# A change to a kernel

A Trainium2 kernel in Tile. Each change is traced through the code before it is run; then its result is given, and at the end why.

## The inputs

From the reference program:

~~~python
D_MODEL = 1024
BATCH = 1
SEQ = 512
DEPTH = 1
CHUNK = 64
Q_BLOCK = 128
N_MEM = 256
EPS = 1e-6
SSD_HEADS = 16
SSD_HEAD_DIM = 64
SSD_D_INNER = SSD_HEADS * SSD_HEAD_DIM
SSD_GROUPS = 4
SSD_STATE = 128
SSD_CONV = 4
SSD_XBC = SSD_D_INNER + 2 * SSD_GROUPS * SSD_STATE
MLA_HEADS = 16
MLA_Q_RANK = 384
MLA_KV_RANK = 256
MLA_NOPE = 64
MLA_ROPE = 32
MLA_V = 64
ROPE_THETA = 10000.0
MIX_WIDTH = SSD_D_INNER + MLA_HEADS * MLA_V
IN_SSD = SSD_D_INNER + SSD_XBC + SSD_HEADS
IN_MLA = MLA_Q_RANK + MLA_KV_RANK + MLA_ROPE
IN_WIDTH = IN_SSD + IN_MLA
MEM_HEADS = 4
MEM_HEAD_DIM = D_MODEL // MEM_HEADS
D_FF = 2816
FFN_CONV = 3
kernel_name = "hybrid_ssd_mla_memory_convffn_block"
~~~

The reference program's inputs, by name, type and shape:

~~~text
x: float32 [1, 512, 1024]
mem: float32 [1, 256, 1024]
positions: int32 [1, 512]
norm_mix_w: float32 [1, 1024]
w_in: float32 [1, 1024, 3760]
ssd_conv_w: float32 [1, 4, 2048]
ssd_conv_b: float32 [1, 2048]
ssd_dt_bias: float32 [1, 16]
ssd_a_log: float32 [1, 16]
ssd_d: float32 [1, 16]
ssd_norm_w: float32 [1, 1024]
mla_q_norm_w: float32 [1, 384]
mla_w_q_up: float32 [1, 384, 1536]
mla_kv_norm_w: float32 [1, 256]
mla_w_kv_up: float32 [1, 256, 2048]
w_out: float32 [1, 2048, 1024]
norm_memx_w: float32 [1, 1024]
norm_mem_w: float32 [1, 1024]
w_mem_q: float32 [1, 1024, 1024]
w_mem_k: float32 [1, 1024, 1024]
w_mem_v: float32 [1, 1024, 1024]
w_mem_o: float32 [1, 1024, 1024]
norm_ffn_w: float32 [1, 1024]
w_ffn_up: float32 [1, 1024, 5632]
ffn_conv_w: float32 [1, 3, 5632]
ffn_conv_b: float32 [1, 5632]
w_ffn_down: float32 [1, 2816, 1024]
norm_final_w: float32 [1024]
~~~

## The kernel

This version passes the check below.

~~~python
from contextlib import ExitStack
import numpy as np
import concourse.bass as bass
import concourse.tile as tile
from concourse import mybir
from concourse._compat import with_exitstack
F32 = mybir.dt.float32
F32R = mybir.dt.float32r
I32 = mybir.dt.int32
AF = mybir.ActivationFunctionType
ALU = mybir.AluOpType
AX = mybir.AxisListType
P = 128
T = 512
NT = T // P
D = 1024
KD = D // P
EPS = 1e-6
SSD_H, SSD_G, SSD_N = 16, 4, 128
HPG = SSD_H // SSD_G
GW = 256
MLA_H, QR, KVR, NOPE, ROPE, VD = 16, 384, 256, 64, 32, 64
QH = NOPE + ROPE
KROWS = QH + NT
C_X, C_B, C_C, C_DT = 1024, 2048, 2560, 3072
LATW = SSD_H + QR + KVR + ROPE
MEM_H, MEM_D, NMEM = 4, 256, 256
FF = 2816
FM = FF // P
MASK_NEG = -float(2 ** 100)
NCONST = 6 * P
def shape_constants():
    t = np.arange(P)[:, None]
    l = np.arange(P)[None, :]
    cen = ((t > 63) & (t <= l)).astype(np.float32) - ((t > l) & (t <= 63))
    c = np.concatenate([t == l, t <= l, cen, t <= l, t > l, np.ones((P, P))], axis=1).astype(np.float32)
    m = np.zeros((NT, 2, T), np.float32)
    for j in range(NT):
        m[j, 0, j * P:j * P + 64] = 1.0
        m[j, 1, j * P + 64:(j + 1) * P] = MASK_NEG
    f = np.array([np.float32(1.0) / np.float32(np.float64(10000.0) ** np.float64(np.float32(i) / np.float32(ROPE)))
                  for i in range(0, ROPE, 2)], np.float32).reshape(1, ROPE // 2)
    return c, m, f
def two_pi_parts():
    rest, parts = 2.0 * np.pi, []
    for _ in range(3):
        e = int(np.floor(np.log2(rest))) - 11
        p = np.floor(rest / 2.0 ** e) * 2.0 ** e
        parts.append(float(p))
        rest -= p
    return parts
@with_exitstack
def tile_block(ctx, tc, x, mem, positions, norm_mix_w, w_in, ssd_conv_w, ssd_conv_b, ssd_dt_bias,
               ssd_a_log, ssd_d, ssd_norm_w, mla_q_norm_w, mla_w_q_up, mla_kv_norm_w, mla_w_kv_up,
               w_out, norm_memx_w, norm_mem_w, w_mem_q, w_mem_k, w_mem_v, w_mem_o, norm_ffn_w,
               w_ffn_up, ffn_conv_w, ffn_conv_b, w_ffn_down, norm_final_w, consts, masks, inv_freq,
               out):
    nc = tc.nc
    PS = bass.MemoryType.PSUM
    base = ctx.enter_context(tc.tile_pool(name="base", bufs=1))
    psum = ctx.enter_context(tc.tile_pool(name="psum", bufs=1, space=PS))
    dram = ctx.enter_context(tc.tile_pool(name="dram", bufs=1, space=bass.MemoryType.DRAM))
    def bank(tag, bufs):
        return psum.tile([P, 512], F32, name=tag, tag=tag, bufs=bufs)
    def acc_bank():
        return bank("acc", 3)
    def tr_bank():
        return bank("tr", 2)
    def s_bank():
        return bank("s", 2)
    def pv_bank():
        return bank("pv", 1)
    def f32(ap):
        return ap.bitcast(F32)
    def split(hi, lo, src, scale=None):
        if scale is None:
            first = nc.scalar.copy(hi, src)
            nc.vector.tensor_tensor(lo, src, f32(hi), ALU.subtract)
            return first.ins
        else:
            nc.scalar.activation(hi, src, AF.Copy, scale=scale)
            nc.vector.scalar_tensor_tensor(lo, src, scale, f32(hi), ALU.mult, ALU.subtract)
    def mm3(acc, lhs, rhs, first, last):
        (lh, ll), (rh, rl) = lhs, rhs
        nc.tensor.matmul(acc, lhsT=lh, rhs=rh, start=first, stop=False)
        nc.tensor.matmul(acc, lhsT=lh, rhs=rl, start=False, stop=False)
        nc.tensor.matmul(acc, lhsT=ll, rhs=rh, start=False, stop=last)
    def tsl(t):
        return slice(t * P, (t + 1) * P)
    cst = base.tile([P, 2 * P], F32, name="cst")
    ident, tril = cst[:, 0:P], cst[:, P:2 * P]
    neg_half = base.tile([P, 1], F32, name="neg_half")
    nc.vector.memset(neg_half, -0.5)
    def transpose(dst, src):
        n = src.shape[0]
        nc.tensor.transpose(dst, src, ident[:n, :n])
    def row_tile(r, src):
        n = r.shape[-1]
        nc.sync.dma_start(r, src.broadcast_to([P, n]))
        return r
    def k4(shape, name, dt=F32):
        return base.tile(list(shape), dt, name=name, tag="k4", bufs=13)
    def k1(shape, name, dt=F32):
        return base.tile(list(shape), dt, name=name, tag="k1", bufs=8)
    def kx(shape, name, dt=F32):
        return base.tile(list(shape), dt, name=name, tag="kx", bufs=1)
    def small(shape, name, bufs=4, dt=F32):
        return base.tile(shape, dt, name=name, tag=name, bufs=bufs)
    def rstd_of(ss, n, tag=""):
        ms = small([P, 1], "ms" + tag, 2 if tag else 4)
        nc.vector.tensor_scalar(ms, ss, 1.0 / n, EPS, ALU.mult, ALU.add)
        rs = small([P, 1], "rs" + tag, 2 if tag else 4)
        nc.gpsimd.tensor_tensor(rs, ms, neg_half, ALU.pow)
        return rs
    def wload(src, a, b):
        raw = base.tile([P, a, b], F32, name="wr", tag="wr", bufs=3)
        nc.sync.dma_start(raw, src)
        return raw
    def wsplit(raw, pool=False):
        _, a, b = raw.shape
        hi = base.tile([P, a, b], F32R, name="wh", tag="wh", bufs=4)
        lo = base.tile([P, a, b], F32R, name="wl", tag="wl", bufs=4)
        if pool:
            nc.scalar.copy(hi, raw)
            nc.vector.tensor_tensor(lo[:, 0:a // 2], raw[:, 0:a // 2], f32(hi[:, 0:a // 2]), ALU.subtract)
            nc.gpsimd.tensor_tensor(lo[:, a // 2:], raw[:, a // 2:], f32(hi[:, a // 2:]), ALU.subtract)
        else:
            split(hi, lo, raw)
        return hi, lo
    def wpage(src, a, b):
        return wsplit(wload(src, a, b))
    def wcols(w, c0, n, k0=0):
        v = w[k0:k0 + D, c0:c0 + n].rearrange("(k p) c -> p k c", p=P)
        if n == P:
            hi, lo = wpage(v, KD, n)
            return [(hi[:, 4 * j:4 * j + 4], lo[:, 4 * j:4 * j + 4]) for j in range(2)]
        return [wpage(v[:, 4 * j:4 * j + 4], 4, n) for j in range(2)]
    def fm_pass(acc, pages, m, act, n0, n1):
        for k in range(KD):
            hi, lo = pages[k // 4]
            mm3(acc[:, n0:n1], (hi[:, k % 4, tsl(m)], lo[:, k % 4, tsl(m)]),
                (act[0][:, k, n0:n1], act[1][:, k, n0:n1]), k == 0, k == KD - 1)
    def gemm_fm(pages, m, act, n, evac):
        acc = acc_bank()[:, :n]
        fm_pass(acc, pages, m, act, 0, n)
        evac(acc)
    def gemm_tm(pages, t, act, n, evac):
        ah, al = act
        acc = acc_bank()[:, :n]
        for k in range(KD):
            hi, lo = pages[k // 4]
            mm3(acc, (ah[:, k, tsl(t)], al[:, k, tsl(t)]), (hi[:, k % 4], lo[:, k % 4]), k == 0, k == KD - 1)
        evac(acc)
    def sq_part(src, ss, junk):
        nc.scalar.activation(junk, src, AF.Square, accum_out=ss)
    def ss_total(parts):
        ss = small([P, 1], "ss")
        nc.vector.tensor_reduce(ss, parts, axis=AX.X, op=ALU.add)
        return ss
    def norm_T(xn, src, wrow, hi, lo, t, ss=None):
        if ss is None:
            ss = small([P, 1], "ss")
            nc.scalar.activation(xn, src, AF.Square, accum_out=ss)
        rs = rstd_of(ss, D)
        for j in range(2):
            h = slice(512 * j, 512 * (j + 1))
            nc.vector.scalar_tensor_tensor(xn[:, h], src[:, h], rs, wrow[:, h], ALU.mult, ALU.mult)
            ps = tr_bank().rearrange("p (k t) -> p k t", k=4)
            for k in range(4):
                transpose(ps[:, k], xn[:, tsl(4 * j + k)])
            split(hi[:, 4 * j:4 * j + 4, tsl(t)], lo[:, 4 * j:4 * j + 4, tsl(t)], ps)
    def act_pair(tag, shape=(P, KD, T)):
        return [base.tile(list(shape), F32R, name=f"{tag}{i}", tag=f"{tag}{i}", bufs=1) for i in "hl"]
    def page(name):
        return base.tile([P, 2, T], F32R, name=name, tag="L", bufs=5)
    hT = act_pair("A")
    fcw = base.tile([P, 3, 2 * FM], F32, name="fcw")
    fcb = base.tile([P, 2 * FM], F32, name="fcb")
    scw = base.tile([P, 4, 16], F32, name="scw")
    scb = base.tile([P, 16], F32, name="scb")
    cosb = base.tile([P, NT, ROPE], F32, name="cosb")
    sinb = base.tile([P, NT, ROPE], F32, name="sinb")
    dt = base.tile([P, NT, SSD_H], F32, name="dt")
    dec = base.tile([P, 3, NT, SSD_H], F32, name="dec")
    cenT = base.tile([P, NT, SSD_H], F32, name="cenT")
    drow = base.tile([P, SSD_H], F32, name="drow")
    acT = dram.tile([NT, SSD_H, P], F32, name="acT")
    memT_d = dram.tile([P, 2, KD, NMEM], F32, name="memT_d")
    x1_d = dram.tile([NT, P, D], F32, name="x1_d")
    H2 = ROPE // 2
    latx = kx([P, 13 * 256], "lat")
    lat = latx[:, 0:NT * LATW].rearrange("p (t c) -> p t c", t=NT)
    def lat_units(c0, n):
        box = {}
        def unit(t):
            if t == 0 and c0:
                box["p"] = wcols(w_in[0], C_DT + c0, n)
            gemm_tm(box["p"], t, hT, n, lambda a: nc.scalar.copy(lat[:, t, c0:c0 + n], a))
        return [lambda t=t: unit(t) for t in range(NT)], box
    if True:
        lat0, lat0_box = lat_units(0, 256)
        nw = k4([1, D], "nw")
        nc.sync.dma_start(nw, norm_mix_w)
        xt = [k4([P, D], "x") for t in range(NT)]
        for h in range(2):
            nc.sync.dma_start(xt[0][:, 512 * h:512 * (h + 1)], x[0, tsl(0), 512 * h:512 * (h + 1)])
        nc.sync.dma_start(ident, consts[:, 0:P])
        raws = [wload(w_in[0][512 * j:512 * (j + 1), C_DT:C_DT + 256].rearrange("(k p) c -> p k c", p=P), 4, 256)
                for j in range(2)]
        for t in range(1, NT):
            nc.sync.dma_start(xt[t], x[0, tsl(t), :])
        nc.sync.dma_start(tril, consts[:, P:2 * P])
        ones = k1([1, P], "ones")
        nc.vector.memset(ones, 1.0)
        wrow = []
        start = tc.manual_schedule(engines={mybir.EngineType.Activation, mybir.EngineType.DVE})
        start.__enter__()
        for h in range(2):
            wrow.append(s_bank())
            nc.tensor.matmul(wrow[h], lhsT=ones, rhs=nw[:, 512 * h:512 * (h + 1)], start=True, stop=True)
        xns = [k4([P, D], "xn") for _ in range(NT)]
        ss0 = k1([P, 2], "ss0")
        for h in range(2):
            nc.scalar.activation(xns[0][:, 512 * h:512 * (h + 1)], xt[0][:, 512 * h:512 * (h + 1)], AF.Square,
                                 accum_out=ss0[:, h:h + 1])
        sst = [ss_total(ss0)]
        rstd = {0: rstd_of(ss_total(ss0), D)}
        ps_ = {}
        def sq(t):
            ss = small([P, 1], "ss")
            nc.scalar.activation(xns[t], xt[t], AF.Square, accum_out=ss)
            rstd[t] = rstd_of(ss, D)
        def tr(t):
            for j in range(2):
                h = slice(512 * j, 512 * (j + 1))
                nc.vector.scalar_tensor_tensor(xns[t][:, h], xt[t][:, h], rstd[t], wrow[j], ALU.mult, ALU.mult)
                ps = ps_[t, j] = tr_bank().rearrange("p (k t) -> p k t", k=4)
                for k in range(4):
                    transpose(ps[:, k], xns[t][:, tsl(4 * j + k)])
        def ev(t):
            for j in range(2):
                last = split(hT[0][:, 4 * j:4 * j + 4, tsl(t)], hT[1][:, 4 * j:4 * j + 4, tsl(t)], ps_[t, j])
            return last
        pages = lat0_box["p"] = []
        tr(0)
        pages.append(wsplit(raws[0], True))
        pages.append(wsplit(raws[1], True))
        ev(0)
        sq(1)
        sq(2)
        tr(1)
        lat0[0]()
        ev(1)
        tr(2)
        sq(3)
        ev(2)
        lat0[1]()
        tr(3)
        last = ev(3)
        lat0[2]()
        lat0[3]()
        start.__exit__(None, None, None)
        dcst = k4([P, 4 * P], "dcst")
        nc.sync.dma_start(dcst, consts[:, 2 * P:])
        nc.sync.dma_start(drow, ssd_d.broadcast_to([P, SSD_H]))
        W = NT * SSD_H
        dtw = k4([P, 16, 64], "dtw")
        bias = row_tile(dtw[:, 0, 0:SSD_H], ssd_dt_bias)
        alog = row_tile(dtw[:, 0, 16:16 + SSD_H], ssd_a_log)
        ea = dtw[:, 0, 32:32 + SSD_H]
        nc.scalar.activation(ea, alog, AF.Exp)
        nc.vector.tensor_scalar(ea, ea, -1.0, None, ALU.mult)
        dt_n = iter(range(1, 16))
        def dt_tile(name):
            return dtw[:, next(dt_n)].rearrange("p (t h) -> p t h", t=NT)
        u = dt_tile("u")
        nc.vector.tensor_tensor(u, lat[:, :, 0:SSD_H], bias.unsqueeze(1).broadcast_to([P, NT, SSD_H]), ALU.add)
        e = dt_tile("e")
        nc.vector.scalar_tensor_tensor(e, u, -1.0, u, ALU.mult, ALU.min)
        nc.scalar.activation(e, e, AF.Exp)
        den = dt_tile("den")
        nc.vector.tensor_scalar(den, e, 2.0, None, ALU.add)
        nc.vector.reciprocal(den, den)
        sv = dt_tile("sv")
        nc.vector.tensor_tensor(sv, e, den, ALU.mult)
        s2 = dt_tile("s2")
        nc.vector.tensor_tensor(s2, sv, sv, ALU.mult)
        ser = dt_tile("ser")
        nc.vector.tensor_scalar(ser, s2, 1.0 / 19, None, ALU.mult)
        for i in range(17, 2, -2):
            nc.vector.scalar_tensor_tensor(ser, ser, 1.0 / i, s2, ALU.add, ALU.mult)
        nc.vector.tensor_tensor(sv, sv, sv, ALU.add)
        nc.vector.scalar_tensor_tensor(ser, ser, 1.0, sv, ALU.add, ALU.mult)
        nc.vector.scalar_tensor_tensor(dt, u, 0.0, ser, ALU.max, ALU.add)
        adt = dt_tile("adt")
        nc.vector.tensor_tensor(adt, dt, ea.unsqueeze(1).broadcast_to([P, NT, SSD_H]), ALU.mult)
        adt2 = adt.rearrange("p t h -> p (t h)")
        cen = dcst[:, 0:P]
        ps = s_bank()
        nc.tensor.matmul(ps[0:W, 0:P], lhsT=adt2, rhs=cen, start=True, stop=True)
        act_ = k1([W, P], "acT_sb")
        nc.vector.tensor_copy(act_, ps[0:W, 0:P])
        nc.sync.dma_start(acT.rearrange("t h l -> (t h) l"), act_)
        ps = s_bank()
        nc.tensor.matmul(ps[:, 0:W], lhsT=cen, rhs=adt2, start=True, stop=True)
        nc.vector.tensor_copy(cenT.rearrange("p t h -> p (t h)"), ps[:, 0:W])
        ps = s_bank()
        for i in range(3):
            nc.tensor.matmul(ps[:, i * W:(i + 1) * W], lhsT=dcst[:, tsl(i + 1)], rhs=adt2, start=True, stop=True)
        nc.scalar.activation(dec.rearrange("p i t h -> p (i t h)"), ps[:, 0:3 * W], AF.Exp)
        cw = k4([16, 5, P], "cw")
        nc.sync.dma_start(cw[:, 0:4], ssd_conv_w[0].rearrange("k (m p) -> m k p", p=P))
        nc.sync.dma_start(cw[:, 4], ssd_conv_b[0].rearrange("(m p) -> m p", p=P))
        ps = tr_bank()
        for k in range(5):
            transpose(ps[:, k * 16:(k + 1) * 16], cw[:, k])
        nc.vector.tensor_scalar(scw.rearrange("p k m -> p (k m)"), ps[:, 0:64], 0.5, None, ALU.mult)
        nc.vector.tensor_scalar(scb, ps[:, 64:80], 0.5, None, ALU.mult)
        fw = k4([2 * FM, 4, P], "fw")
        nc.sync.dma_start(fw[:, 0:3], ffn_conv_w[0].rearrange("k (m p) -> m k p", p=P))
        nc.sync.dma_start(fw[:, 3], ffn_conv_b[0].rearrange("(m p) -> m p", p=P))
        ps = tr_bank()
        psv = ps[:, 0:4 * 2 * FM].rearrange("p (k m) -> p k m", k=4)
        for k in range(4):
            transpose(psv[:, k], fw[:, k])
        nc.vector.tensor_scalar(fcw[:, :, 0:FM], psv[:, 0:3, 0:FM], 0.5, None, ALU.mult)
        nc.vector.tensor_copy(fcw[:, :, FM:], psv[:, 0:3, FM:])
        nc.vector.tensor_scalar(fcb[:, 0:FM], psv[:, 3, 0:FM], 0.5, None, ALU.mult)
        nc.vector.tensor_copy(fcb[:, FM:], psv[:, 3, FM:])
        rot = k4([P, 6, 64], "rot")
        pi_ = rot[:, 5, 0:NT].bitcast(I32)
        nc.sync.dma_start(pi_, positions[0].rearrange("(t p) -> p t", p=P))
        pf = rot[:, 0, 0:NT]
        nc.vector.tensor_copy(pf, pi_)
        fr = row_tile(rot[:, 0, 16:16 + H2], inv_freq)
        ang, kk, klo = (rot[:, i].rearrange("p (t f) -> p t f", t=NT) for i in (1, 2, 3))
        nc.vector.tensor_tensor(ang, pf.unsqueeze(2).broadcast_to([P, NT, H2]),
                                fr.unsqueeze(1).broadcast_to([P, NT, H2]), ALU.mult)
        magic = float(3 * 2 ** 22)
        nc.vector.tensor_scalar(kk, ang, float(1.0 / (2 * np.pi)), magic, ALU.mult, ALU.add)
        nc.vector.tensor_scalar(kk, kk, magic, None, ALU.subtract)
        khi = rot[:, 4].rearrange("p (t f) -> p t f", t=NT).bitcast(F32R)
        split(khi, klo, kk)
        for part in two_pi_parts():
            nc.vector.scalar_tensor_tensor(ang, f32(khi), -part, ang, ALU.mult, ALU.add)
            nc.vector.scalar_tensor_tensor(ang, klo, -part, ang, ALU.mult, ALU.add)
        lim = float(np.float32(3.1415925))
        nc.vector.tensor_scalar(ang, ang, -lim, lim, ALU.max, ALU.min)
        nc.vector.scalar_tensor_tensor(kk, ang, -1.0, ang, ALU.mult, ALU.min)
        nc.vector.tensor_scalar(kk, kk, float(np.pi / 2), None, ALU.add)
        nc.scalar.activation(sinb[:, :, H2:], ang, AF.Sin)
        nc.scalar.activation(cosb[:, :, 0:H2], kk, AF.Sin)
        nc.vector.tensor_copy(cosb[:, :, H2:], cosb[:, :, 0:H2])
        nc.vector.tensor_scalar(sinb[:, :, 0:H2], sinb[:, :, H2:], -1.0, None, ALU.mult)
        mrow = row_tile(k4([P, D], "mrow"), norm_mem_w)
        mT = base.tile([P, 2, KD, NMEM], F32R, name="mT", tag="Bh", bufs=1)
        for s in range(2):
            mr = k4([P, D], "mr")
            nc.sync.dma_start(mr, mem[0, tsl(s), :])
            norm_T(k4([P, D], "xn"), mr, mrow, mT[:, 0], mT[:, 1], s)
        nc.sync.dma_start(memT_d, f32(mT))
    yS = act_pair("B")
    if True:
        def conv_silu(acc, m, i):
            cb_ = cu[i]
            u, th = cb_[:, 0], cb_[:, 1]
            nc.scalar.activation(u, acc, AF.Identity, scale=scw[:, 3, m:m + 1], bias=scb[:, m:m + 1])
            for s in (1, 2, 3):
                nc.vector.scalar_tensor_tensor(u[:, s:], acc[:, :T - s], scw[:, 3 - s, m:m + 1], u[:, s:],
                                               ALU.mult, ALU.add)
            nc.scalar.activation(th, u, AF.Tanh)
            nc.vector.scalar_tensor_tensor(th, th, 1.0, u, ALU.add, ALU.mult)
            return th
        def to_rows(src):
            ps = tr_bank().rearrange("p (t f) -> p t f", t=NT)
            for t in range(NT):
                transpose(ps[:, t], src[:, tsl(t)])
            return ps
        grp = [dict() for _ in range(SSD_G)]
        BC = {"B": [], "C": []}
        cu, Br, xrow, Ms, xss = [], [], [], [], []
        def new(lst, shape, name, dt=F32):
            lst.append(k4(shape, name, dt))
        new(cu, [P, 2, T], "cu")
        BC["B"].append(page("bc"))
        new(Br, [P, 2, NT, P], "Br", F32R)
        new(cu, [P, 2, T], "cu")
        BC["C"].append(page("bc"))
        new(xrow, [P, NT, GW], "xrow")
        BC["B"].append(page("bc"))
        zrow = base.tile([P, NT, GW], F32, name="zrow", tag="L", bufs=5)
        aE = k4([P, 2, HPG, P], "aE")
        gw = [k1([P, GW], "gw")]
        cbms = k1([P, 2, P], "cbm")
        xx = k4([P, 4, HPG, 64], "xdD")
        xd, xDs = xx[:, 0:2], [xx[:, 2], xx[:, 3]]
        new(Ms, [P, 2, HPG, P], "M", F32R)
        new(xss, [P, 2, 2, GW], "xs", F32R)
        new(Ms, [P, 2, HPG, P], "M", F32R)
        new(xss, [P, 2, 2, GW], "xs", F32R)
        Shl = [k1([P, GW], "S", F32R) for _ in range(2)]
        Sraw = small([P, GW], "S", 1)
        y1 = k1([P, HPG, 64], "y1")
        ys = [k1([P, GW], "y") for _ in range(2)]
        new(Br, [P, 2, NT, P], "Br", F32R)
        BC["C"].append(page("bc"))
        new(xrow, [P, NT, GW], "xrow")
        gw.append(k1([P, GW], "gw"))
        xo = [latx[:, NT * LATW + 256 * i:NT * LATW + 256 * (i + 1)] for i in range(2)]
        def bc_unit(g, which):
            st = grp[g]
            def evac(acc):
                v = conv_silu(acc, (8 if which == "B" else 12) + g, which == "C")
                st[which] = BC[which][g % 2]
                split(st[which][:, 0], st[which][:, 1], v)
                st["v"] = v
            gemm_fm(wcols(w_in[0], (C_B if which == "B" else C_C) + P * g, P), 0, hT, T, evac)
        def bc_rows(g, which):
            st = grp[g]
            if which == "B":
                st["Br"] = Br[g % 2]
                split(st["Br"][:, 0], st["Br"][:, 1], to_rows(st["v"]))
        def x_unit(g, j):
            st = grp[g]
            if j == 0:
                st["x"] = xrow[g % 2]
                st["xp"] = wcols(w_in[0], C_X + GW * g, GW)
            def evac(acc):
                st["v"] = conv_silu(acc, 2 * g + j, j)
            gemm_fm(st["xp"], j, hT, T, evac)
        def x_rows(g, j):
            nc.scalar.copy(grp[g]["x"][:, :, tsl(j)], to_rows(grp[g]["v"]))
        def z_unit(g, t):
            st = grp[g]
            if t == 0:
                st["z"] = zrow
                st["zp"] = wcols(w_in[0], GW * g, GW)
                st["gw"] = row_tile(gw[g % 2], ssd_norm_w[:, g * GW:(g + 1) * GW])
            def evac(acc):
                zt = st["z"][:, t]
                nc.scalar.activation(zt, acc, AF.Tanh, scale=0.5)
                nc.vector.scalar_tensor_tensor(zt, zt, 1.0, acc, ALU.add, ALU.mult)
            gemm_tm(st["zp"], t, hT, GW, evac)
        def xbc_units(g):
            return [(lambda w=w: bc_unit(g, w), lambda w=w: bc_rows(g, w)) for w in "BC"] + \
                   [(lambda j=j: x_unit(g, j), lambda j=j: x_rows(g, j)) for j in range(2)]
        def bch(a, n=64):
            return a.unsqueeze(2).broadcast_to([P, HPG, n])
        def h3(a):
            return a.rearrange("p (h d) -> p h d", h=HPG)
        def ssd_a(g, c):
            st, hs = grp[g], slice(g * HPG, (g + 1) * HPG)
            B, C = st["B"], st["C"]
            b = (g * NT + c) % 2
            E = aE[:, b]
            nc.gpsimd.dma_start(E, acT[c, hs, :].unsqueeze(0).broadcast_to([P, HPG, P]))
            cb = s_bank()[:, 0:P]
            mm3(cb, (B[:, 0, tsl(c)], B[:, 1, tsl(c)]), (C[:, 0, tsl(c)], C[:, 1, tsl(c)]), True, True)
            cbm = cbms[:, b]
            nc.vector.tensor_tensor(cbm, cb, tril, ALU.mult)
            for h in range(HPG):
                hh = g * HPG + h
                nc.scalar.activation(E[:, h], E[:, h], AF.Relu, scale=-1.0, bias=cenT[:, c, hh:hh + 1])
            nc.scalar.activation(E, E, AF.Exp, scale=-1.0)
            nc.vector.tensor_tensor(E, E, cbm.unsqueeze(1).broadcast_to([P, HPG, P]), ALU.mult)
            M = Ms[b]
            split(M[:, 0], M[:, 1], E)
            xr = h3(st["x"][:, c])
            nc.gpsimd.tensor_tensor(xd[:, 0], xr, bch(dt[:, c, hs]), ALU.mult)
            nc.gpsimd.tensor_tensor(xd[:, 1], xd[:, 0], bch(dec[:, 1, c, hs]), ALU.mult)
            xs = xss[b]
            split(xs[:, 0], xs[:, 1], xd.rearrange("p i h d -> p i (h d)"))
            xD = xDs[b]
            nc.gpsimd.tensor_tensor(xD, xr, bch(drow[:, hs]), ALU.mult)
            st[c] = (M, xs, xD)
        def ssd_b(g, c):
            st, hs = grp[g], slice(g * HPG, (g + 1) * HPG)
            C, Br = st["C"], st["Br"]
            M, xs, xD = st[c]
            if c:
                yo = s_bank()[:, 0:GW]
                S = st["S"][1]
                mm3(yo, (C[:, 0, tsl(c)], C[:, 1, tsl(c)]), S, True, True)
                nc.vector.tensor_tensor(y1, h3(yo), bch(dec[:, 0, c, hs]), ALU.mult)
                nc.gpsimd.tensor_tensor(xD, xD, y1, ALU.add)
            if c < NT - 1:
                sn = s_bank()[:, 0:GW]
                mm3(sn, (Br[:, 0, c], Br[:, 1, c]), (xs[:, 0, 1], xs[:, 1, 1]), True, True)
                if c == 0:
                    raw = Sraw
                    nc.scalar.copy(raw, sn)
                else:
                    raw = st["S"][0]
                    nc.gpsimd.tensor_tensor(h3(raw), h3(raw), bch(dec[:, 2, c, hs]), ALU.mult)
                    nc.vector.tensor_tensor(raw, sn, raw, ALU.add)
                split(Shl[0], Shl[1], raw)
                st["S"] = (raw, Shl)
            yd = h3(pv_bank()[:, 0:GW])
            for h in range(HPG):
                d = slice(h * 64, (h + 1) * 64)
                mm3(yd[:, h], (M[:, 0, h], M[:, 1, h]), (xs[:, 0, 0, d], xs[:, 1, 0, d]), True, True)
            y = ys[(g * NT + c) % 2]
            nc.vector.tensor_tensor(h3(y), yd, xD, ALU.add)
            nc.vector.scalar_tensor_tensor(y, y, 0.5, st["z"][:, c], ALU.mult, ALU.mult)
            ss = small([P, 1], "ssy", 2)
            sq_part(y, ss, xD.rearrange("p h d -> p (h d)"))
            rs = rstd_of(ss, GW, "y")
            nc.vector.scalar_tensor_tensor(y, y, rs, st["gw"], ALU.mult, ALU.mult)
            st["y", c] = y
        def ssd_d(g, c):
            y = grp[g].pop(("y", c))
            ps = tr_bank()[:, 0:GW].rearrange("p (k t) -> p k t", k=2)
            for k in range(2):
                transpose(ps[:, k], y[:, tsl(k)])
            split(yS[0][:, 2 * g:2 * g + 2, tsl(c)], yS[1][:, 2 * g:2 * g + 2, tsl(c)], ps)
        LT = []
        def lat_norm(t):
            if t == 0:
                LT.extend(k4([P, 2, T], "lt", F32R) for _ in range(3))
                LT.extend(page("lt") for _ in range(2))
                qkl = k4([P, 1024], "qkl")
                box["qw"], box["kvw"] = row_tile(qkl[:, 0:QR], mla_q_norm_w), row_tile(qkl[:, QR:QR + KVR], mla_kv_norm_w)
                box["ln"] = qkl[:, QR + KVR:]
                nc.vector.tensor_scalar(box["qw"], box["qw"], float(QH) ** -0.5, None, ALU.mult)
                x4 = k4([P, 4, 256], "xo")
                xo.extend(x4[:, i] for i in range(4))
            if True:
                for o, n, w, l0, l1, ln in ((0, QR, box["qw"], 0, 3, box["ln"]), (QR, KVR, box["kvw"], 3, 5, gw[0])):
                    ss = small([P, 1], "ssl", 2)
                    src = lat[:, t, SSD_H + o:SSD_H + o + n]
                    nc.scalar.activation(ln, src, AF.Square, accum_out=ss)
                    rs = rstd_of(ss, n, "l")
                    nc.vector.scalar_tensor_tensor(ln, src, rs, w, ALU.mult, ALU.mult)
                    ps = tr_bank().rearrange("p (k t) -> p k t", k=4)
                    for k in range(l0, l1):
                        transpose(ps[:, k - l0], ln[:, tsl(k - l0)])
                    for k in range(l0, l1):
                        split(LT[k][:, 0, tsl(t)], LT[k][:, 1, tsl(t)], ps[:, k - l0])
                kr = lat[:, t, SSD_H + QR + KVR:]
                tmp = small([P, ROPE], "krt", 1)
                nc.vector.tensor_tensor(tmp[:, 0:H2], kr[:, H2:], sinb[:, t, 0:H2], ALU.mult)
                nc.vector.tensor_tensor(tmp[:, H2:], kr[:, 0:H2], sinb[:, t, H2:], ALU.mult)
                nc.vector.tensor_tensor(kr, kr, cosb[:, t], ALU.mult)
                nc.vector.tensor_tensor(kr, kr, tmp, ALU.add)
        with tc.issue_after(last):
            for u, rows in xbc_units(0):
                u()
                rows()
        box = {}
        def out_part(half, i):
            j, t = divmod(i, NT)
            cc = slice(256 * j, 256 * (j + 1))
            if t == 0:
                v = w_out[0][512 * half:512 * (half + 1), cc].rearrange("(k p) c -> p k c", p=P)
                box["p"] = wpage(v, 4, 256)
            hi, lo = box["p"]
            xs_ = (xo1 if half else xo)[i % (4 if half else 6)]
            nc.sync.dma_start(xs_, x1_d[t, :, cc] if half else x[0, tsl(t), cc])
            acc = acc_bank()[:, 0:256]
            for k in range(4):
                kk = 4 * half + k
                mm3(acc, (yS[0][:, kk, tsl(t)], yS[1][:, kk, tsl(t)]), (hi[:, k], lo[:, k]), k == 0, k == 3)
            nc.vector.tensor_tensor(xs_, acc, xs_, ALU.add)
            nc.sync.dma_start(x1_d[t, :, cc], xs_)
        seq = [(g, c) for g in range(SSD_G) for c in range(NT)]
        late = lat_units(256, 256)[0] + lat_units(512, LATW - 512)[0]
        parts = [lambda i=i: out_part(0, i) for i in range(16)]
        ssd_a(0, 0)
    yM = act_pair("A")
    if True:
        qrow = [k4([P, 2, 4, QH], "qrow") for _ in range(2)]
        kts, qts = [], []
        def setup_kq():
            for b in range(2):
                kt = k4([P, 2, T], f"kt{b}", F32R)
                qt = k4([P, 2, T], f"qt{b}", F32R)
                for i, (tl, w) in enumerate(((qt, masks[:, 0]), (kt, masks[:, 1]))):
                    nc.vector.memset(f32(tl[QH:KROWS, 1]), 0.0)
                    nc.gpsimd.dma_start(tl[QH:KROWS, 0], w)
                kts.append(kt)
                qts.append(qt)
            ps = tr_bank()
            for t in range(NT):
                transpose(ps[0:QH, tsl(t)], lat[:, t, LATW - QH:])
            for kt in kts:
                split(kt[NOPE:QH, 0], kt[NOPE:QH, 1], ps[NOPE:QH])
        st = {}
        rts = [k1([P, 4, ROPE], "rt") for _ in range(2)]
        wkh, wkl = (page(n).rearrange("p i (n c) -> p i n c", n=2) for n in ("wkh", "wkl"))
        vs = [k4([P, 2, 2, 4, VD], "v", F32R) for _ in range(2)]
        pbs = [k4([P, 1024], "p") for _ in range(2)]
        p1s = [k1([P, 2 * P], "p1") for _ in range(2)]
        xo1 = [k1([P, 256], "xs_") for _ in range(4)]
        PT = kx([P, 2, 13, P], "PT", F32R)
        yt = base.tile([P, T], F32, name="yt", tag="L", bufs=5)
        def q_up(q4):
            wq = mla_w_q_up[0][:, q4 * 4 * QH:(q4 + 1) * 4 * QH].rearrange("(k p) c -> p k c", p=P)
            pa = wpage(wq[:, 0:2], 2, 4 * QH)
            pb = wpage(wq[:, 2:3], 1, 4 * QH)
            st["q"] = []
            for t in range(NT):
                acc = acc_bank()[:, 0:4 * QH]
                for k in range(3):
                    hi, lo = (pa[0][:, k], pa[1][:, k]) if k < 2 else (pb[0][:, 0], pb[1][:, 0])
                    mm3(acc, (LT[k][:, 0, tsl(t)], LT[k][:, 1, tsl(t)]), (hi, lo), k == 0, k == 2)
                r = qrow[t // 2][:, t % 2]
                nc.scalar.copy(r.rearrange("p h c -> p (h c)"), acc)
                tm = rts[t % 2]
                bc = lambda a: a.unsqueeze(1).broadcast_to([P, 4, a.shape[1]])
                nc.gpsimd.tensor_tensor(tm[:, :, 0:H2], r[:, :, NOPE + H2:], bc(sinb[:, t, 0:H2]), ALU.mult)
                nc.gpsimd.tensor_tensor(tm[:, :, H2:], r[:, :, NOPE:NOPE + H2], bc(sinb[:, t, H2:]), ALU.mult)
                nc.gpsimd.tensor_tensor(r[:, :, NOPE:], r[:, :, NOPE:], bc(cosb[:, t]), ALU.mult)
                nc.gpsimd.tensor_tensor(r[:, :, NOPE:], r[:, :, NOPE:], tm, ALU.add)
                st["q"].append(r)
        def kv_page(q4):
            wkv = mla_w_kv_up[0][:, q4 * 512:(q4 + 1) * 512].rearrange("(k p) c -> p k c", p=P)
            raw = base.tile([P, 2, 512], F32, name="wr", tag="wr", bufs=3)
            nc.sync.dma_start(raw, wkv)
            for k in range(2):
                pv4 = lambda tl: tl[:, k].rearrange("p n (h d) -> p h n d", h=4)
                split(pv4(wkh), pv4(wkl), raw[:, k].rearrange("p (h n d) -> p h n d", h=4, n=2))
        def v_up():
            kh, kl = wkh, wkl
            st["v"] = []
            for t in range(NT):
                acc = acc_bank()[:, 0:256]
                for k in range(2):
                    mm3(acc, (LT[3 + k][:, 0, tsl(t)], LT[3 + k][:, 1, tsl(t)]), (kh[:, k, 1], kl[:, k, 1]),
                        k == 0, k == 1)
                v = vs[t // 2][:, t % 2]
                a4 = acc.rearrange("p (r e d) -> p r e d", r=2, e=2)
                nc.scalar.copy(v[:, :, 0::3], a4)
                nc.vector.tensor_tensor(v[:, :, 1:3], a4, f32(v[:, :, 0::3]), ALU.subtract)
                st["v"].append(v)
        def k_pair(pr):
            kh, kl = wkh, wkl
            acc = acc_bank()
            for k in range(2):
                mm3(acc, (kh[:, k, 0, tsl(pr)], kl[:, k, 0, tsl(pr)]), (LT[3 + k][:, 0], LT[3 + k][:, 1]), k == 0, k == 1)
            for e in range(2):
                split(kts[e][0:NOPE, 0], kts[e][0:NOPE, 1], acc[e * NOPE:(e + 1) * NOPE])
        def prep(h):
            if h % 4 == 0:
                kv_page(h // 4)
            if h % 2 == 0:
                k_pair(h % 4 // 2)
            ps = tr_bank()
            for t in range(NT):
                transpose(ps[0:QH, tsl(t)], st["q"][t][:, h % 4])
            split(qts[h % 2][0:QH, 0], qts[h % 2][0:QH, 1], ps[0:QH])
        POFF = (384, None, 0, 512)
        def scores(h, qi):
            q, k = qts[h % 2], kts[h % 2]
            n = P * (qi + 1)
            s = s_bank()[:, 0:n]
            mm3(s, (q[0:KROWS, 0, tsl(qi)], q[0:KROWS, 1, tsl(qi)]), (k[0:KROWS, 0, 0:n], k[0:KROWS, 1, 0:n]), True, True)
            nm = small([P, 1], "nm")
            nc.vector.tensor_reduce(nm, s, axis=AX.X, op=ALU.max, negate=True)
            p_ = p1s[h % 2] if qi == 1 else pbs[h % 2][:, POFF[qi]:POFF[qi] + n]
            rsum = small([P, 1], "rsum")
            nc.scalar.activation(p_, s, AF.Exp, bias=nm, accum_out=rsum)
            ri = small([P, 1], "ri")
            nc.vector.reciprocal(ri, rsum)
            nc.gpsimd.tensor_scalar(p_, p_, ri, 1.0, ALU.mult, ALU.mult)
            st["p", h, qi] = p_
        def probs_T(h, qi):
            p_ = st.pop(("p", h, qi))
            ps = tr_bank()[:, 0:P * (qi + 1)].rearrange("p (k t) -> p k t", t=P)
            for k in range(qi + 1):
                transpose(ps[:, k], p_[:, tsl(k)])
            split(PT[:, 0, qi:4 * qi + 1:3], PT[:, 1, qi:4 * qi + 1:3], ps)
        def pv(h):
            h4, e = h % 4, h % 2
            acc = pv_bank()
            for kt in range(NT):
                lhs = st["v"][kt][:, h4 // 2, 2 * e:2 * e + 2].rearrange("p e d -> p (e d)")
                for i in range(2):
                    nc.tensor.matmul(acc[:, kt * P:], lhsT=lhs, rhs=PT[:, i, 4 * kt:3 * kt + NT],
                                     start=(kt == 0 and i == 0), stop=(kt == NT - 1 and i == 1))
            y = yt
            main, other = (slice(0, VD), slice(VD, P)) if e == 0 else (slice(VD, P), slice(0, VD))
            nc.scalar.copy(y[main], acc[other])
            nc.vector.tensor_tensor(y[main], acc[main], y[main], ALU.add)
            if e == 1:
                split(yM[0][:, h // 2], yM[1][:, h // 2], y)
        mem = {}
        def mem_k(m):
            if m == 0:
                mem["T"] = base.tile([P, 2, KD, NMEM], F32R, name="memT", tag="Bh", bufs=1)
                mem["K"] = base.tile([P, 2, KD, NMEM], F32R, name="memk", tag="Bl", bufs=1)
                for i in range(2):
                    nc.gpsimd.dma_start(mem["T"][:, i], memT_d[:, i])
            if m % 2 == 0:
                mem["p"] = wcols(w_mem_k[0], P * m, 256)
            mk_, mT_ = mem["K"], mem["T"]
            gemm_fm(mem["p"], m % 2, (mT_[:, 0], mT_[:, 1]), NMEM, lambda a: split(mk_[:, 0, m], mk_[:, 1, m], a))
        def part(n):
            for _ in range(n):
                parts.pop(0)()
        for i, (g, c) in enumerate(seq):
            if g + 1 < SSD_G:
                if c == 0:
                    fills = xbc_units(g + 1)
                fills[c][0]()
            z_unit(g, c)
            if g + 1 < SSD_G:
                fills[c][1]()
            elif c < 2:
                for u in late[4 * c:4 * c + 4]:
                    u()
            if i:
                ssd_d(*seq[i - 1])
            if i + 1 < len(seq):
                ssd_a(*seq[i + 1])
            else:
                setup_kq()
                q_up(0)
            if g + 1 == SSD_G and c:
                lat_norm(2 * c - 2) if c < 3 else None
                part(2)
                lat_norm(2 * c - 1) if c < 3 else None
            ssd_b(g, c)
            if g + 1 == SSD_G and c:
                part(2)
        prep(0)
        ssd_d(*seq[-1])
        mv_ = []
        def mem_v(i):
            j, s = divmod(i, 2)
            mact = (mem["T"][:, 0], mem["T"][:, 1])
            if s == 0:
                mem["p"] = wcols(w_mem_v[0], 256 * j, 256)
                mv_.append(page("memv").rearrange("p i (s d) -> p i s d", s=2))
            mv = mv_[j]
            gemm_tm(mem["p"], s, mact, 256, lambda a: split(mv[:, 0, s], mv[:, 1, s], a))
        v_units = [lambda i=i: mem_v(i) for i in range(8)]
        fills = parts + [lambda i=i: out_part(1, i) for i in range(16)] + [lambda m=m: mem_k(m) for m in range(8)]
        fills += v_units[:4]
        def FILL(i, qi):
            return int(i < 0) or int(qi == 1 or (qi == 2 and i > 6))
        for i in range(-1, MLA_H):
            if i >= 0 and i % 4 == 0:
                v_up()
            for qi in range(NT):
                if i + 1 < MLA_H:
                    scores(i + 1, qi)
                if qi == 3 and i + 2 < MLA_H:
                    prep(i + 2)
                if i >= 0:
                    probs_T(i, qi)
                for _ in range(FILL(i, qi)):
                    if fills:
                        fills.pop(0)()
            if i >= 0:
                pv(i)
            if i % 4 == 1 and i + 3 < MLA_H:
                q_up((i + 3) // 4)
        for u in fills:
            u()
    class Pages:
        def __init__(self, tiles, i):
            self.tiles, self.i = tiles, i
        def __getitem__(self, ix):
            p, k, n = ix
            return self.tiles[k][p, self.i, n]
    mk_, mT = mem["K"], mem["T"]
    mact = (mT[:, 0], mT[:, 1])
    xt = []
    for t in range(NT):
        xx = k4([P, D], "x")
        nc.sync.dma_start(xx, x1_d[t])
        xt.append(xx)
    def residual(w, k0, act):
        ssp = small([P, NT, 4], "ssp", 2)
        def unit(j, t, pages):
            def evac(acc):
                xs_ = xt[t][:, 256 * j:256 * (j + 1)]
                nc.vector.tensor_tensor(xs_, acc, xs_, ALU.add)
                sq_part(xs_, ssp[:, t, j:j + 1], acc)
            gemm_tm(pages, t, act, 256, evac)
        for j in range(4):
            pages = wcols(w, 256 * j, 256, k0)
            if j < 3:
                for t in range(NT):
                    unit(j, t, pages)
        return ssp, lambda t: unit(3, t, pages)
    ssp, last_unit = residual(w_out[0], D, yM)
    for t in range(NT):
        last_unit(t)
    if True:
        wrow = row_tile(k4([P, D], "wrow"), norm_memx_w)
        h2 = act_pair("A")
        xn2 = kx([P, 3, D], "xn2")
        for i, u in enumerate(v_units[4:]):
            u()
            t = i - 0
            if 0 <= t < NT:
                norm_T(xn2[:, t % 3], xt[t], wrow, h2[0], h2[1], t, ss_total(ssp[:, t]))
        qbuf = base.tile([P, 2, 2, 2, T], F32R, name="mq", tag="Bh", bufs=1)
        oM = [k4([P, 2, T], "oM", F32R) for _ in range(KD)]
        qs = {}
        def mq(hd, m):
            if m == 0:
                qs["p"] = wcols(w_mem_q[0], MEM_D * hd, MEM_D)
            q = qbuf[:, hd % 2, m]
            gemm_fm(qs["p"], m, h2, T, lambda a: split(q[:, 0], q[:, 1], a, float(MEM_D) ** -0.5))
            qs[hd, m] = q
        def msc(hd, t):
            s = s_bank()[:, 0:NMEM]
            for m in range(2):
                q = qs[hd, m]
                mm3(s, (q[:, 0, tsl(t)], q[:, 1, tsl(t)]), (mk_[:, 0, 2 * hd + m], mk_[:, 1, 2 * hd + m]), m == 0, m == 1)
            nm = small([P, 1], "nm")
            nc.vector.tensor_reduce(nm, s, axis=AX.X, op=ALU.max, negate=True)
            p_ = probs[:, t]
            rsum = small([P, 1], "rsum")
            nc.scalar.activation(p_, s, AF.Exp, bias=nm, accum_out=rsum)
            ri = small([P, 1], "ri")
            nc.vector.reciprocal(ri, rsum)
            nc.gpsimd.tensor_scalar(p_, p_, ri, 1.0, ALU.mult, ALU.mult)
            qs["s", t] = p_
        def mpt(PT, t):
            ps = tr_bank()[:, 0:NMEM].rearrange("p (k t) -> p k t", t=P)
            for k in range(2):
                transpose(ps[:, k], qs["s", t][:, tsl(k)])
            split(PT[:, 0, :, tsl(t)], PT[:, 1, :, tsl(t)], ps)
        probs = k4([P, NT, NMEM], "mp")
        for m in range(2):
            mq(0, m)
        PT = kx([P, 2, 2, T], "mPT", F32R)
        for hd in range(MEM_H):
            for t in range(NT):
                msc(hd, t)
            if hd + 1 < MEM_H:
                mq(hd + 1, 0)
            for t in range(NT):
                mpt(PT, t)
            if hd + 1 < MEM_H:
                mq(hd + 1, 1)
            for m in range(2):
                acc = pv_bank()
                for s in range(2):
                    mm3(acc, (mv_[hd][:, 0, s, tsl(m)], mv_[hd][:, 1, s, tsl(m)]), (PT[:, 0, s], PT[:, 1, s]), s == 0, s == 1)
                split(oM[2 * hd + m][:, 0], oM[2 * hd + m][:, 1], acc)
        ssp, last_unit = residual(w_mem_o[0], 0, (Pages(oM, 0), Pages(oM, 1)))
    if True:
        h3t = act_pair("A")
        wrow = row_tile(k4([P, D], "wrow"), norm_ffn_w)
        xn3 = kx([P, 3, D], "xn3")
        E_ = mybir.EngineType
        with tc.manual_schedule(engines={E_.PE, E_.Activation, E_.DVE}):
            pg0 = wcols(w_ffn_up[0], 0, 256)
            accs0 = []
            rs3, ps3 = {}, {}
            def sums(t):
                rs3[t] = rstd_of(ss_total(ssp[:, t]), D)
            def scaled(t):
                for j in range(2):
                    h = slice(512 * j, 512 * (j + 1))
                    nc.vector.scalar_tensor_tensor(xn3[:, t % 3, h], xt[t][:, h], rs3[t], wrow[:, h], ALU.mult, ALU.mult)
            def turn(t):
                for j in range(2):
                    ps = ps3[t, j] = (s_bank() if t % 2 else tr_bank()).rearrange("p (k t) -> p k t", k=4)
                    for k in range(4):
                        transpose(ps[:, k], xn3[:, t % 3, tsl(4 * j + k)])
            def store(t):
                for j in range(2):
                    split(h3t[0][:, 4 * j:4 * j + 4, tsl(t)], h3t[1][:, 4 * j:4 * j + 4, tsl(t)], ps3[t, j])
            last_unit(0)
            sums(0)
            scaled(0)
            last_unit(1)
            sums(1)
            scaled(1)
            last_unit(2)
            sums(2)
            turn(0)
            turn(1)
            store(0)
            scaled(2)
            store(1)
            last_unit(3)
            sums(3)
            turn(2)
            accs0 += [acc_bank() for _ in range(2)]
            store(2)
            for n0 in (0, 256):
                for m in range(2):
                    fm_pass(accs0[m], pg0, m, h3t, n0, n0 + 256)
                if n0 == 0:
                    scaled(3)
                    turn(3)
                    store(3)
        acts = []
        for tag in ("Bh", "Bl"):
            tl = base.tile([P, 4, 2, T], F32R, name="actB", tag=tag, bufs=1)
            acts += [tl[:, i] for i in range(4)]
        acts += [page("act") for _ in range(5)]
        acts += [k4([P, 2, T], "act", F32R) for _ in range(9)]
        cbuf = kx([P, 6, T], "cbuf")
        rot_ = {}
        def ctile(name):
            i = rot_[name] = 1 - rot_.get(name, 1)
            return cbuf[:, ("ug", "uv", "th").index(name) * 2 + i]
        def conv(acc, m, name):
            u = ctile(name)
            nc.scalar.activation(u, acc, AF.Identity, scale=fcw[:, 2, m:m + 1], bias=fcb[:, m:m + 1])
            for s in (1, 2):
                nc.vector.scalar_tensor_tensor(u[:, s:], acc[:, :T - s], fcw[:, 2 - s, m:m + 1], u[:, s:],
                                               ALU.mult, ALU.add)
            return u
        def gate(g):
            th = ctile("th")
            nc.scalar.activation(th, g, AF.Tanh)
            nc.vector.scalar_tensor_tensor(th, th, 1.0, g, ALU.add, ALU.mult)
            return th
        for j in range(FM // 2):
            pg = wcols(w_ffn_up[0], 256 * j, 256) if j else pg0
            ths = []
            for m in range(2):
                if j == 0:
                    ths.append(gate(conv(accs0[m], m, "ug")))
                else:
                    gemm_fm(pg, m, h3t, T, lambda a: ths.append(gate(conv(a, 2 * j + m, "ug"))))
            pv_ = wcols(w_ffn_up[0], FF + 256 * j, 256)
            for m in range(2):
                mi = 2 * j + m
                def evac(a):
                    th = ths[m]
                    nc.vector.tensor_tensor(th, th, conv(a, FM + mi, "uv"), ALU.mult)
                    split(acts[mi][:, 0], acts[mi][:, 1], th)
                gemm_fm(pv_, m, h3t, T, evac)
        fin = kx([P, 3, T], "fin")
        frow = row_tile(fin[:, 0:2].rearrange("p a n -> p (a n)"), norm_final_w)
        ssf = small([P, NT, 3], "ssf", 1)
        def down(nh, ts_, staggered=False):
            full, halves = (slice(0, 512),), (slice(0, 256), slice(256, 512))
            cols = {t: halves if staggered and t == ts_[-1] else full for t in ts_}
            accs = {}
            for t in ts_:
                for c in cols[t]:
                    accs[t, c.start] = (acc_bank() if len(accs) < 3 else s_bank())[:, 0:c.stop - c.start]
            held = []
            def add(t, kp, page, c):
                hi, lo = page
                for k in range(2):
                    kt = 2 * kp + k
                    mm3(accs[t, c.start], (acts[kt][:, 0, tsl(t)], acts[kt][:, 1, tsl(t)]), (hi[:, k, c], lo[:, k, c]),
                        kt == 0, kt == FM - 1)
            for kp in range(FM // 2):
                v = w_ffn_down[0][kp * 2 * P:(kp + 1) * 2 * P, nh * 512:(nh + 1) * 512].rearrange("(k p) c -> p k c", p=P)
                page = wpage(v, 2, 512)
                if staggered and kp >= FM // 2 - 3:
                    held.append((kp, page))
                else:
                    for t in ts_:
                        for c in cols[t]:
                            add(t, kp, page, c)
            for t in ts_:
                for i, c in enumerate(cols[t]):
                    for kp, page in held:
                        add(t, kp, page, c)
                    xs_ = xt[t][:, nh * 512 + c.start:nh * 512 + c.stop]
                    nc.vector.tensor_tensor(xs_, accs[t, c.start], xs_, ALU.add)
                    sq_part(xs_, ssf[:, t, nh + i:nh + i + 1], fin[:, 2, c])
                if nh:
                    finish(t, 1 + len(cols[t]))
        def finish(t, n):
            rs = rstd_of(ss_total(ssf[:, t, 0:n]), D)
            a, b = xt[t][:, 0:512], xt[t][:, 512:]
            nc.vector.scalar_tensor_tensor(b, b, rs, frow[:, 512:], ALU.mult, ALU.mult)
            nc.sync.dma_start(out[0, tsl(t), 512:], b)
            nc.scalar.activation(a, a, AF.Copy, scale=rs)
            nc.sync.dma_start(out[0, tsl(t), 0:512], a)
        down(0, range(NT))
        for t in range(NT):
            nc.vector.tensor_tensor(xt[t][:, 0:512], xt[t][:, 0:512], frow[:, 0:512], ALU.mult)
        down(1, (0, 1))
        down(1, (2, 3), staggered=True)
_INS = ['x', 'mem', 'positions', 'norm_mix_w', 'w_in', 'ssd_conv_w', 'ssd_conv_b', 'ssd_dt_bias',
        'ssd_a_log', 'ssd_d', 'ssd_norm_w', 'mla_q_norm_w', 'mla_w_q_up', 'mla_kv_norm_w',
        'mla_w_kv_up', 'w_out', 'norm_memx_w', 'norm_mem_w', 'w_mem_q', 'w_mem_k', 'w_mem_v',
        'w_mem_o', 'norm_ffn_w', 'w_ffn_up', 'ffn_conv_w', 'ffn_conv_b', 'w_ffn_down', 'norm_final_w']
def kernel(**inputs):
    import concourse.bacc as _bacc
    from concourse.bass_utils import run_bass_kernel_spmd as _run
    nc = _bacc.Bacc("TRN2", target_bir_lowering=False, num_devices=1)
    arrays, args = {}, []
    named = [(n, np.ascontiguousarray(inputs[n])) for n in _INS]
    named[-1] = ('norm_final_w', named[-1][1].reshape(1, D))
    named += list(zip(('consts', 'masks', 'inv_freq'), shape_constants()))
    for name, a in named:
        arrays[f"in_{name}_dram"] = a
        args.append(nc.dram_tensor(f"in_{name}_dram", a.shape, mybir.dt.from_np(a.dtype), kind="ExternalInput").ap())
    args.append(nc.dram_tensor("out_0_dram", (1, T, D), F32, kind="ExternalOutput").ap())
    with tile.TileContext(nc, schedule_with_timeline_sim=True) as tc:
        tile_block(tc, *args)
    r = _run(nc, [arrays], core_ids=[0])
    return r.results[0]["out_0_dram"]
~~~

## The check

Each version is built for the chip and then run in the instruction-level simulator with its race detector on. The run must end, and the outputs must be finite and agree with the reference within bounds. A version can fail by a data race, a semaphore race, a deadlock, NaN or inf, wrong values, a read of memory that it has not written, or a refusal by the build. The simulator fills memory that was never written with NaN and refuses most reads of bytes that still belong to an earlier tile. Tile gives a tile its slot at its first write; tiles of one tag take their slots in the order in which the code first writes them, while other ready work may be reordered; a deadlock over slots is found when the kernel is built. The race detector takes semaphore waits and drains, with what follows from them, as order. Queue order serves between TensorE's matmuls and transposes, except in the row-tile case below; on another engine it does not order a compute instruction's write after an earlier compute instruction's read, whatever the distance. It also counts as data races, when nothing orders them, two engines on one PSUM bank and 32-partition quadrant, reads included; two matmuls from different row tiles of one tiling mode into one bank and quadrant; and two Pool instructions in which different Q7 cores both read or both write the same 16 partitions, the cores being counted from each operand's start partition. A wait on an engine's compute instruction covers its earlier compute instructions. Most reads of SBUF or PSUM bytes last written under another tensor's name are refused, padding included.

## Change 1, to the kernel above

~~~diff
--- before.py
+++ after.py
@@ -793,7 +793,7 @@
         xn2 = kx([P, 3, D], "xn2")
         for i, u in enumerate(v_units[4:]):
             u()
-            t = i - 0
+            t = i - 1
             if 0 <= t < NT:
                 norm_T(xn2[:, t % 3], xt[t], wrow, h2[0], h2[1], t, ss_total(ssp[:, t]))
         qbuf = base.tile([P, 2, 2, 2, T], F32R, name="mq", tag="Bh", bufs=1)
~~~

### Trace

1. The diff has one hunk. In the loop `for i, u in enumerate(v_units[4:])`, `t = i - 0` becomes `t = i - 1`. It touches the index `t` used by `norm_T(xn2[:, t % 3], xt[t], wrow, h2[0], h2[1], t, ss_total(ssp[:, t]))`: the `xn2` slot, the `xt` tile, the token columns of `h2` (tags "Ah", "Al"), the `ssp` row, and the `tr` banks used inside.

2. Trip count. `v_units = [lambda i=i: mem_v(i) for i in range(8)]` has 8 entries, so `v_units[4:]` has 4, and `i` runs 0, 1, 2, 3. That slice is not consumed elsewhere: `fills += v_units[:4]` copies the first four into another list, and popping `fills` leaves `v_units` whole.

3. Trips by hand. i=0: `mem_v(4)`, t = -1, and `0 <= t < NT` is false, so no norm. i=1: `mem_v(5)`, t = 0, norm into `h2[..][:, :, 0:128]`. i=2: `mem_v(6)`, t = 1, columns 128:256. i=3: `mem_v(7)`, t = 2, columns 256:384. The loop ends. t = 3 would need i = 4, which does not exist. Before the change, t took 0, 1, 2, 3.

4. Question: does any other line write `h2` columns 384:512? `h2 = act_pair("A")` creates two F32R tiles [128, 8, 512]. Between it and the next `act_pair("A")` (`h3t`), `h2` appears in this loop and in `mq`, where it is the moving operand. No line after the loop calls `norm_T` with t = 3. Columns 384:512 of both tiles are never written under the name of `h2`.

5. Question: are those columns read? `mq(hd, m)` calls `gemm_fm(qs["p"], m, h2, T, ...)` with n = T = 512, and `fm_pass` reads `act[0][:, k, n0:n1]` with n0 = 0, n1 = 512 and `act[1][:, k, n0:n1]` likewise. The first call, `mq(0, 0)`, reads k = 0, columns 0:512, so 384:512 is included. The read is certain on every schedule.

6. What those bytes hold. Tags "Ah" and "Al" have bufs=1 each. Earlier tenants are `hT` and then `yM`, both [P, KD, T] F32R, the same shape. `yM` was filled fully by `split(yM[0][:, h // 2], yM[1][:, h // 2], y)` for eight odd heads and read by `residual(w_out[0], D, yM)`. The new tile takes the slot at its first write, the `split` in norm t = 0. The bytes at columns 384:512 were last written under the name of `yM`, an earlier tile. They are finite, so NaN from unwritten memory is not the effect; the stated check refuses a read of bytes that still belong to an earlier tile. Were such a read allowed, the last 128 tokens would use wrong activations, but the refusal comes ahead of any comparison.

7. Does the build object sooner? Shapes and dtypes are unaltered, and indices remain in bounds: t in 0..2, `xn2` slots 0, 1, 2. Tile gives `h2` a slot, since its first write exists. The matmul depends on writers in 0:384 only; a partly written tile still has writers and a release. `ssp[:, 3]` is now unread and the last `xt[3]` read by `norm_T` is gone, while `residual(w_mem_o...)` still reads `xt[3]` later; neither blocks a release.

8. Could slot order deadlock? The `small` tag "ss" has bufs=4 and the `tr` tag has bufs=2. One fewer norm removes one `ss` from `ss_total`, one `ms` and `rs`, and two `tr` banks, without altering relative order. The unit `mem_v(4)` without a norm behind it only moves later writes after more matmuls. `mem_v` uses `acc` banks and "L" pages; its order is kept. `mq` places `qbuf` on "Bh" after the last reads of `mem["T"]`, in `mem_v(7)`, which still precede it. No cycle appears.

9. Race question. The remaining norm calls write columns disjoint from one another, and Tile derives waits from tile accesses. With `xn2` of three slots and t = 0, 1, 2, no slot is reused any more, so the former 0-to-3 reuse vanishes. Memory formerly owned by `yM` was read by matmuls before `h2`'s first write, ordered by the slot release. No unordered pair arises ahead of the read in step 5.

10. Weighing. The certain fault is the missing norm for token tile 3, read at once by `mq(0, 0)` across all 512 columns. Build, slot and race checks show nothing sooner. The forecast is a refused read of bytes belonging to the earlier `yM` tile, with wrong values only as the consequence if that check were absent.

Verdict before the run: it reads memory that it has not written, or goes out of bounds (chance of passing: 1 in 100).

### Result

The version read memory that it had not written, or went out of bounds.

~~~text
RuntimeError: Attempt to read data for sbuf tensor Ah_6339 (id: 602) accessed memory that's potentially conflicting with
  - Ah_677 (line 173, id: 109)
~~~

## Trying a fix

Steps 4 to 6 found this: `Ah_6339` is the new `h2` high tile, whose columns 384:512 lack a write; `Ah_677`, likely `yM`, is the earlier tenant. Both come from `act_pair`, line 173. The shifted loop needs a drain: the norm for token tile 3 after `mem_v(7)`.

~~~diff
--- before.py
+++ after.py
@@ -797,4 +797,6 @@
             if 0 <= t < NT:
                 norm_T(xn2[:, t % 3], xt[t], wrow, h2[0], h2[1], t, ss_total(ssp[:, t]))
+        t = NT - 1
+        norm_T(xn2[:, t % 3], xt[t], wrow, h2[0], h2[1], t, ss_total(ssp[:, t]))
         qbuf = base.tile([P, 2, 2, 2, T], F32R, name="mq", tag="Bh", bufs=1)
         oM = [k4([P, 2, T], "oM", F32R) for _ in range(KD)]
~~~

All four norms now run before `mq(0, 0)`, so both `h2` tiles are complete over 512 columns. The one-unit lag stays. Token tile 3 again reuses `xn2` slot 0, as in the passing kernel, and Tile orders that reuse. No tag or space is added, and the `ss` and `tr` sequences keep their own order. The remaining risk is a different schedule from the later norms, which looks small. Chance of passing: 95 in 100.

The patched version passed the check.

The patched version passed, which confirms that `h2` is complete before `mq(0, 0)` and that the later norms raise no race or deadlock. It was not run on a chip. The patch cures the fault by supplying the missing norm, and keeps the one-unit lag for token tiles 0 to 2. The norm for token tile 3 follows all four `mem_v` units, as it did in the passing kernel.

## Why change 1 failed

The rule is that a tile must be written over every byte that a later instruction reads, unless the check lets that read pass: a slot passed on by a tag still holds its earlier tenant's bytes, and the stated check refuses most reads of them under a new name. Before the change, `t = i - 0` gave 0 to 3 and so covered all four token tiles.

A chip would be harmed too (not run): by the code, the memory-attention queries of the last 128 tokens would be computed from stale finite data, giving wrong values without an error.

The trace in hindsight. Steps 3 to 6 decided it, and they hold: the list of values of `t`, the search for another writer, the full-width read, and the one-slot tag. The failing run settles step 6's choice between refused read and wrong values, and step 7's doubt about an earlier build refusal, since the run reached the read. The pass of the patched version shows no second fault behind the first.

To carry over. When a loop index is shifted to stagger work against another list, list the values it takes over the whole trip count and check that the guard or the loop's end does not silently drop a tile, first or last, of a buffer that a later read consumes.
